# A change to a kernel

A Trainium2 kernel in Tile. Each change is traced through the code before it is run; then its result is given, and at the end why.

## The inputs

From the reference program:

~~~python
D_MODEL = 2048
BATCH = 1
SEQ = 256
DEPTH = 1
MIX_WIDTH = D_MODEL
ATTN_WIDTH = MIX_WIDTH // 2
SSM_WIDTH = MIX_WIDTH - ATTN_WIDTH
HEAD_DIM = 64
N_Q_HEADS = ATTN_WIDTH // HEAD_DIM
KV_RATIO = 8
N_KV_HEADS = N_Q_HEADS // KV_RATIO
KV_DIM = N_KV_HEADS * HEAD_DIM
WINDOW = 128
SSM_GROUP = 16
N_SSM_GROUPS = SSM_WIDTH // SSM_GROUP
STATE = 64
IN_COLS = ATTN_WIDTH + 2 * KV_DIM + SSM_WIDTH
D_FF = ((8 * D_MODEL // 3 + 255) // 256) * 256
CONV_WIDTH = 3
EPS = 1e-6
NEG = -1e30
kernel_name = "hybrid_swa_s5_convffn_sandwich_adaln"
_drawn_inputs = setup_inputs
def setup_inputs(seed: int = 0) -> dict:
    key = jax.random.key(seed)
    ks = jax.random.split(key, 32)
    nrm = jax.random.normal
    G, P, H = N_SSM_GROUPS, STATE, SSM_GROUP
    return {
        "x": nrm(ks[0], (BATCH, SEQ, D_MODEL), jnp.float32),
        "c": nrm(ks[1], (BATCH, D_MODEL), jnp.float32),
        "w_ada": nrm(ks[2], (DEPTH, D_MODEL, 6 * D_MODEL), jnp.float32) * (0.5 * D_MODEL ** -0.5),
        "b_ada": nrm(ks[3], (DEPTH, 6 * D_MODEL), jnp.float32) * 0.02,
        "g_pre_mix": 1.0 + 0.1 * nrm(ks[4], (DEPTH, D_MODEL), jnp.float32),
        "g_post_mix": 1.0 + 0.1 * nrm(ks[5], (DEPTH, D_MODEL), jnp.float32),
        "w_in": nrm(ks[6], (DEPTH, D_MODEL, IN_COLS), jnp.float32) * D_MODEL ** -0.5,
        "attn_sinks": nrm(ks[7], (DEPTH, N_Q_HEADS), jnp.float32),
        "lam_re": -0.5 + 0.01 * nrm(ks[8], (DEPTH, G, P), jnp.float32),
        "lam_im": jnp.pi * jnp.arange(P, dtype=jnp.float32)[None, None, :]
                  + 0.01 * nrm(ks[9], (DEPTH, G, P), jnp.float32),
        "log_step": jax.random.uniform(ks[10], (DEPTH, G), jnp.float32,
                                       minval=math.log(1e-3), maxval=math.log(1e-1)),
        "ssm_b_re": nrm(ks[11], (DEPTH, G, P, H), jnp.float32) * (2 * H) ** -0.5,
        "ssm_b_im": nrm(ks[12], (DEPTH, G, P, H), jnp.float32) * (2 * H) ** -0.5,
        "ssm_c_re": nrm(ks[13], (DEPTH, G, H, P), jnp.float32) * 0.5,
        "ssm_c_im": nrm(ks[14], (DEPTH, G, H, P), jnp.float32) * 0.5,
        "ssm_d": nrm(ks[15], (DEPTH, G, H), jnp.float32),
        "w_glu": nrm(ks[16], (DEPTH, SSM_WIDTH, SSM_WIDTH), jnp.float32) * SSM_WIDTH ** -0.5,
        "g_attn_out": 1.0 + 0.1 * nrm(ks[17], (DEPTH, ATTN_WIDTH), jnp.float32),
        "g_ssm_out": 1.0 + 0.1 * nrm(ks[18], (DEPTH, SSM_WIDTH), jnp.float32),
        "w_out": nrm(ks[19], (DEPTH, MIX_WIDTH, D_MODEL), jnp.float32) * MIX_WIDTH ** -0.5,
        "g_pre_ffn": 1.0 + 0.1 * nrm(ks[20], (DEPTH, D_MODEL), jnp.float32),
        "g_post_ffn": 1.0 + 0.1 * nrm(ks[21], (DEPTH, D_MODEL), jnp.float32),
        "w_up": nrm(ks[22], (DEPTH, D_MODEL, 2 * D_FF), jnp.float32) * D_MODEL ** -0.5,
        "conv_w": nrm(ks[23], (DEPTH, CONV_WIDTH, 2 * D_FF), jnp.float32) * CONV_WIDTH ** -0.5,
        "conv_b": nrm(ks[24], (DEPTH, 2 * D_FF), jnp.float32) * 0.01,
        "w_down": nrm(ks[25], (DEPTH, D_FF, D_MODEL), jnp.float32) * D_FF ** -0.5,
    }
def setup_inputs(seed=0):
    import zlib
    import numpy as np
    out = dict(_drawn_inputs(seed))
    spreads = {}
    factors = {'attn_sinks': 3.227, 'lam_re': 8.0, 'conv_b': 7.389}
    for name, (base, spread) in spreads.items():
        noise = np.random.default_rng([zlib.crc32(name.encode()), seed]).standard_normal(out[name].shape)
        drawn = base * np.exp(spread * noise) if base else spread * noise
        out[name] = __import__('jax').numpy.asarray(drawn.astype(out[name].dtype))
    for name, factor in factors.items():
        out[name] = (out[name] * factor).astype(out[name].dtype)
    return out
~~~

## The kernel

This version passes the check below.

~~~python
import math
from contextlib import ExitStack
import concourse.bass as bass
import concourse.tile as tile
from concourse import mybir
from concourse._compat import with_exitstack
F32 = mybir.dt.float32
F32R = mybir.dt.float32r
AF = mybir.ActivationFunctionType
ALU = mybir.AluOpType
AX = mybir.AxisListType
PSUM = bass.MemoryType.PSUM
DRAM = bass.MemoryType.DRAM
P = 128
D = 2048
KD = D // P
S = 256
FF = 5632
KF = FF // P
HD = 64
T = 8
NC = S // T
NQ = 32
SH = 16
EPS = 1e-6
NEG = -1e30
MAGIC = 12582912.0
TWO_PI = 2.0 * math.pi
TP1 = 6.28125
TP2 = 0.0019350051879882812
TP3 = TWO_PI - TP1 - TP2
SH_M, SC_M, GT_M, SH_F, SC_F, GT_F = range(6)
C1 = {}
_off = 0
for _n, _w in (("cT", 16), ("ident", 128), ("bT", 96), ("g_pre_mix", 16), ("g_pre_ffn", 16), ("g_post_ffn", 16),
               ("g_attn", 8), ("g_ssm", 8), ("sinks", 16), ("lam_re", 32), ("lam_im", 32), ("log_step", 32)):
    C1[_n] = (_off, _w)
    _off += _w
C1W = _off
def dap(ap, offset, dims):
    return bass.AP(tensor=ap.tensor, offset=ap.offset + offset, ap=[list(d) for d in dims])
@with_exitstack
def decoder_layer(ctx: ExitStack, tc: tile.TileContext, i, out, dbg=None, upto=99):
    nc = tc.nc
    ctx.enter_context(tc.manual_schedule(engines={mybir.EngineType.SP}))
    V, A, G, PE = nc.vector, nc.scalar, nc.gpsimd, nc.tensor
    const = ctx.enter_context(tc.tile_pool(name="const", bufs=1, reuse_waits="tile"))
    rawp = ctx.enter_context(tc.tile_pool(name="rawp", bufs=5, reuse_waits="tile"))
    keep = ctx.enter_context(tc.tile_pool(name="keep", bufs=1, reuse_waits="tile"))
    dram = ctx.enter_context(tc.tile_pool(name="dram", bufs=1, space=DRAM))
    psum = ctx.enter_context(tc.tile_pool(name="psum", bufs=1, space=PSUM))
    def bank(b, name):
        return psum.tile([P, 512], F32, tag=f"b{b}", name=name)
    cnt = [0]
    def raw(src, cols, name, q=None):
        cnt[0] += 1
        t = rawp.tile([P, 2048], F32, tag="raw", name=f"{name}_{cnt[0]}")
        (q or nc.sync).dma_start(t[:, :cols], src)
        return t
    def show(name, ap):
        if dbg is not None and name in dbg:
            nc.sync.dma_start(dbg[name], ap)
    c1 = const.tile([P, C1W], F32, name="c1")
    nc.sync.dma_start(c1, i["consts"])
    def col(name):
        o_, w_ = C1[name]
        return c1[:, o_:o_ + w_]
    ident = col("ident")
    x1 = keep.tile([P, 2, D], F32, tag="x", name="x1")
    nc.sync.dma_start(x1, i["x"])
    stat = const.tile([P, 64], F32, name="stat")
    neg_half = const.tile([P, 2], F32, name="neg_half")
    V.memset(neg_half, -0.5)
    ones = const.tile([P, P], F32, name="ones")
    V.memset(ones, 1.0)
    e_col = const.tile([P, NQ], F32, name="e_col")
    V.memset(e_col, math.e)
    csil = const.tile([P, KD], F32, name="csil")
    A.activation(csil, col("cT"), AF.Exp, scale=-1.0)
    V.tensor_scalar_add(csil, csil, 1.0)
    V.reciprocal(csil, csil)
    V.tensor_mul(csil, csil, col("cT"))
    cbc = keep.tile([P, D], F32, tag="cbc", name="cbc")
    def bcast_rows(src_cols, dst, b0):
        for n4 in range(4):
            ps = bank(b0 + n4 % 2, "ps_bc")
            for j in range(4):
                k = 4 * n4 + j
                PE.matmul(ps[:, j * P:(j + 1) * P], lhsT=src_cols[:, k:k + 1].to_broadcast([P, P]), rhs=ident,
                          start=True, stop=True)
            A.copy(dst[:, n4 * 512:(n4 + 1) * 512], ps)
    bcast_rows(csil, cbc, 6)
    ada = const.tile([P, 6 * KD], F32, name="ada")
    def ada_granule(vec, m):
        t = raw(i["w_ada"][vec, m], 2048, f"ada{vec}")
        V.tensor_tensor_reduce(t, t, cbc, 1.0, 0.0, ALU.mult, ALU.add,
                               accum_out=ada[:, vec * KD + m:vec * KD + m + 1])
    def acol(vec, m):
        return ada[:, vec * KD + m:vec * KD + m + 1]
    bp1 = const.tile([P, 6 * KD], F32, name="bp1")
    V.tensor_scalar_add(bp1, col("bT"), 1.0)
    shift = const.tile([P, 2, KD], F32, name="shift")
    scale = const.tile([P, 2, KD], F32, name="scale")
    def scale_col(which, vec, g, m):
        V.tensor_scalar(scale[:, which, m:m + 1], acol(vec, m), bp1[:, vec * KD + m:vec * KD + m + 1],
                        col(g)[:, m:m + 1], ALU.add, ALU.mult)
    def shift_col(which, vec, m):
        V.tensor_add(shift[:, which, m:m + 1], acol(vec, m), col("bT")[:, vec * KD + m:vec * KD + m + 1])
    def rstd_of(dst, sums, width, n):
        V.tensor_scalar(dst, sums, 1.0 / n, EPS, ALU.mult, ALU.add)
        G.tensor_tensor(dst, dst, neg_half[:, :width], ALU.pow)
    def act_affine(dst, src, s_, b_, *ops):
        A.activation(dst, src, AF.Identity, scale=s_, bias=b_)
    act = ctx.enter_context(tc.tile_pool(name="act", bufs=1, reuse_waits="tile"))
    s1 = ExitStack()
    p1 = s1.enter_context(tc.tile_pool(name="p1", bufs=1, reuse_waits="tile"))
    p2 = s1.enter_context(tc.tile_pool(name="p2", bufs=1, reuse_waits="tile"))
    hT = [act.tile([P, 8, S], F32, tag=f"A{j}", name=f"hT{j}") for j in range(2)]
    xn = p1.tile([P, 2, D], F32, tag="Z0", name="xn")
    for tt in range(2):
        A.activation(xn[:, tt], x1[:, tt], AF.Square, accum_out=stat[:, tt:tt + 1])
    rstd_of(stat[:, 2:4], stat[:, 0:2], 2, D)
    for tt in range(2):
        A.activation(xn[:, tt], x1[:, tt], AF.Copy, scale=stat[:, 2 + tt:3 + tt])
    for k in range(0, KD, 2):
        ps = bank(6 + (k // 2) % 2, "ps_xt")
        for kk in range(2):
            for tt in range(2):
                PE.transpose(ps[:, kk * S + tt * P:kk * S + (tt + 1) * P], xn[:, tt, (k + kk) * P:(k + kk + 1) * P], ident)
        A.copy(hT[k // 8][:, k % 8:k % 8 + 2].rearrange("p a b -> p (a b)"), ps)
    t1 = p1.tile([P, 4096], F32, tag="Z1", name="t1")
    t1o = [0]
    def tmp1(*dims):
        n = math.prod(dims)
        t = t1[:, t1o[0]:t1o[0] + n]
        t1o[0] += n
        if len(dims) > 1:
            names = "abcd"[:len(dims)]
            t = t.rearrange(f"p ({' '.join(names)}) -> p {' '.join(names)}", **dict(zip(names, dims)))
        return t
    b_in = tmp1(2, NQ, SH)
    G.dma_start(b_in, i["ssm_b"])
    b_re, b_im = b_in[:, 0], b_in[:, 1]
    lr, li = col("lam_re"), col("lam_im")
    dt, mag, ang, nn, rr, ab, sn, cs = (tmp1(NQ) for _ in range(8))
    G.tensor_tensor(dt, e_col, col("log_step"), ALU.pow)
    V.tensor_mul(mag, lr, dt)
    G.tensor_tensor(mag, e_col, mag, ALU.pow)
    V.tensor_mul(ang, li, dt)
    V.tensor_scalar(nn, ang, 1.0 / TWO_PI, MAGIC, ALU.mult, ALU.add)
    V.tensor_scalar_add(nn, nn, -MAGIC)
    V.scalar_tensor_tensor(rr, nn, -TP1, ang, ALU.mult, ALU.add)
    V.scalar_tensor_tensor(rr, nn, -TP2, rr, ALU.mult, ALU.add)
    V.scalar_tensor_tensor(rr, nn, -TP3, rr, ALU.mult, ALU.add)
    V.tensor_scalar(rr, rr, 3.1415925, -3.1415925, ALU.min, ALU.max)
    V.scalar_tensor_tensor(ab, rr, -1.0, rr, ALU.mult, ALU.max)
    half_pi = const.tile([P, 1], F32, name="half_pi")
    V.memset(half_pi, math.pi / 2)
    A.activation(sn, rr, AF.Sin)
    A.activation(cs, ab, AF.Sin, scale=-1.0, bias=half_pi)
    pw = [const.tile([P, NQ, T + 1], F32, name=f"pw{r}") for r in range(3)]
    V.memset(pw[0][:, :, 0:1], 1.0)
    V.memset(pw[1][:, :, 0:1], 0.0)
    V.tensor_mul(pw[0][:, :, 1], mag, cs)
    V.tensor_mul(pw[1][:, :, 1], mag, sn)
    ptmp = tmp1(NQ, 4)
    for n in (1, 2, 4):
        t = ptmp[:, :, :n]
        sr = pw[0][:, :, n:n + 1].to_broadcast([P, NQ, n])
        si = pw[1][:, :, n:n + 1].to_broadcast([P, NQ, n])
        zr, zi = (pw[r][:, :, 1:n + 1] for r in range(2))
        orr, oi = (pw[r][:, :, n + 1:2 * n + 1] for r in range(2))
        V.tensor_mul(orr, zr, sr)
        V.tensor_mul(t, zi, si)
        V.tensor_sub(orr, orr, t)
        V.tensor_mul(oi, zr, si)
        V.tensor_mul(t, zi, sr)
        V.tensor_add(oi, oi, t)
    V.tensor_scalar_mul(pw[2], pw[1], -1.0)
    rv = [tmp1(NQ, T) for r in range(2)]
    for j in range(T):
        for r in range(2):
            G.tensor_copy(rv[r][:, :, j], pw[r][:, :, T - j])
    den, t0, am1, fr, fi = (tmp1(NQ) for _ in range(5))
    a_re, a_im = pw[0][:, :, 1], pw[1][:, :, 1]
    V.tensor_mul(den, lr, lr)
    V.tensor_mul(t0, li, li)
    V.tensor_add(den, den, t0)
    V.reciprocal(den, den)
    V.tensor_scalar_add(am1, a_re, -1.0)
    V.tensor_mul(fr, am1, lr)
    V.tensor_mul(t0, a_im, li)
    V.tensor_add(fr, fr, t0)
    V.tensor_mul(fr, fr, den)
    V.tensor_mul(fi, a_im, lr)
    V.tensor_mul(t0, am1, li)
    V.tensor_sub(fi, fi, t0)
    V.tensor_mul(fi, fi, den)
    bb = p1.tile([P, 2, NQ, SH], F32, name="bb")
    btmp = tmp1(NQ, SH)
    frb = fr.unsqueeze(2).to_broadcast([P, NQ, SH])
    fib = fi.unsqueeze(2).to_broadcast([P, NQ, SH])
    V.tensor_mul(bb[:, 0], b_re, frb)
    V.tensor_mul(btmp, b_im, fib)
    V.tensor_sub(bb[:, 0], bb[:, 0], btmp)
    V.tensor_mul(bb[:, 1], b_im, frb)
    V.tensor_mul(btmp, b_re, fib)
    V.tensor_add(bb[:, 1], bb[:, 1], btmp)
    QN = 4
    def cmul(dst, p_re, p_im, m_re, m_im, op, tmp):
        V.tensor_mul(dst, p_re, m_re)
        V.tensor_mul(tmp, p_im, m_im)
        V.tensor_tensor(dst, dst, tmp, op)
    def bp(t):
        return t.unsqueeze(3).to_broadcast([P, QN, T, SH])
    def bm(t):
        return t.unsqueeze(2).to_broadcast([P, QN, T, SH])
    W = p1.tile([P, NQ, 2, P], F32, tag="WM", name="W")
    tmp = tmp1(QN, T, SH)
    def w_chunk(qc):
        qs = slice(qc * QN, (qc + 1) * QN)
        wt = act.tile([P, 2, QN, T, SH], F32, tag=f"B{qc % 2}", name=f"wt{qc}")
        rr_, ri_ = rv[0][:, qs], rv[1][:, qs]
        br_, bi_ = bb[:, 0, qs], bb[:, 1, qs]
        cmul(wt[:, 0], bp(rr_), bp(ri_), bm(br_), bm(bi_), ALU.subtract, tmp)
        cmul(wt[:, 1], bp(rr_), bp(ri_), bm(bi_), bm(br_), ALU.add, tmp)
        for q2 in range(QN // 2):
            ps = bank(7, "ps_wt")
            for qq in range(2):
                for r in range(2):
                    PE.transpose(ps[:, (qq * 2 + r) * P:(qq * 2 + r + 1) * P],
                                 wt[:, r, q2 * 2 + qq].rearrange("p a b -> p (a b)"), ident)
            q = qc * QN + q2 * 2
            A.copy(W[:, q:q + 2].rearrange("p a b c -> p (a b c)"), ps)
    czd = p2.tile([P, 2048], F32, tag="X", name="czd")
    c_in = czd[:, 0:1024].rearrange("p (a b c) -> p a b c", a=2, b=NQ)
    ztmp = czd[:, 1152:1664].rearrange("p (a b c) -> p a b c", a=QN, b=T)
    G.dma_start(c_in, i["ssm_c"])
    Z = []
    def z_chunk(qc):
        if qc == 0:
            Z.extend(p1.tile([P, NQ, T, SH], F32, tag=f"Z{r}", name=f"Z{r}") for r in range(2))
        qs = slice(qc * QN, (qc + 1) * QN)
        pr, pi, pn = (pw[r][:, qs, :T] for r in range(3))
        cr_, ci_ = c_in[:, 0, qs], c_in[:, 1, qs]
        cmul(Z[0][:, qs], bp(pr), bp(pi), bm(cr_), bm(ci_), ALU.subtract, ztmp)
        cmul(Z[1][:, qs], bp(pn), bp(pr), bm(cr_), bm(ci_), ALU.subtract, ztmp)
    W_AT = (2, 3, 4, 6, 7, 8, 9, 10)
    Z_AT = (11, 12, 14, 15)
    accA = [bank(b, f"accA{b}") for b in range(7)]
    for k in range(KD):
        ada_granule(SC_M, k)
        ada_granule(SH_M, k)
        wt = raw(i["w_in_a"][k], 1792, "win")
        scale_col(0, SC_M, "g_pre_mix", k)
        shift_col(0, SH_M, k)
        hk = hT[k // 8][:, k % 8]
        A.activation(hk, hk, AF.Identity, scale=scale[:, 0, k:k + 1], bias=shift[:, 0, k:k + 1])
        for ct in range(14):
            PE.matmul(accA[ct // 2][:, (ct % 2) * S:(ct % 2 + 1) * S], lhsT=wt[:, ct * P:(ct + 1) * P], rhs=hk,
                      start=(k == 0 and ct % 2 == 0), stop=(k == KD - 1), skip_group_check=True)
        if k in W_AT:
            w_chunk(W_AT.index(k))
        if k in Z_AT:
            z_chunk(Z_AT.index(k))
    wb, rw = {}, {}
    def ld_winb(k4):
        wb[k4] = raw(i["w_in_b"][k4], 2048, "winb")
    def ld_row(n):
        rw[n] = raw(i["w_row"][n], 2048, "wrow")
    accB = []
    def mm_winb(k4):
        if k4 == 0:
            accB.extend(bank(b, f"accB{b}") for b in range(2))
        wt = wb.pop(k4)
        for kk in range(4):
            k = 4 * k4 + kk
            for ct in range(4):
                PE.matmul(accB[ct // 2][:, (ct % 2) * S:(ct % 2 + 1) * S], lhsT=wt[:, kk * 512 + ct * P:kk * 512 + (ct + 1) * P],
                          rhs=hT[k // 8][:, k % 8], start=(k == 0 and ct % 2 == 0), stop=(k == KD - 1), skip_group_check=True)
    cpad = p2.tile([P, KD, 32], F32, name="cpad")
    G.memset(cpad, 0.0)
    G.tensor_copy(cpad[:, :, 0], csil)
    g1r = const.tile([P, 512], F32, name="g1r")
    rowps = []
    def mm_row(k):
        if k == 0:
            rowps.append(bank(4, "rowps"))
        t = rw.pop(k)
        for j in range(4):
            PE.matmul(rowps[0][32 * j:32 * j + 32, :], lhsT=cpad[:, k], rhs=t[:, j * 512:(j + 1) * 512], start=(k == 0),
                      stop=(k == KD - 1), tile_position=(0, 32 * j), skip_group_check=True)
        if k == KD - 1:
            bg = raw(i["bg_row"], 1024, "bg")
            V.scalar_tensor_tensor(g1r, rowps[0], 1.0, bg[:, :512], ALU.add, ALU.add)
            V.tensor_mul(g1r, g1r, bg[:, 512:1024])
    ld_winb(0)
    ld_winb(1)
    uT = act.tile([P, 8, T, NC], F32, tag="B0", name="uT")
    ud = dram.tile([8, T, SH, 8, NC], F32, name="ud")
    U = act.tile([P, 64, NC], F32, tag="B1", name="U")
    for b in range(4):
        (A.copy if b % 2 == 0 else V.tensor_copy)(
            uT[:, 2 * b:2 * b + 2], accA[b].rearrange("p (m c j) -> p m j c", m=2, j=T))
        for m in (2 * b, 2 * b + 1):
            nc.sync.dma_start(ud[m].rearrange("j h g c -> (h g) j c"), uT[:, m])
    kT = p2.tile([P, S], F32, name="kT")
    vT = p2.tile([P, S], F32, name="vT")
    A.copy(kT, accA[4][:, :S])
    A.copy(vT, accA[4][:, S:])
    mm_winb(0)
    vtok = p2.tile([P, 2, P], F32, name="vtok")
    ps = bank(4, "ps_vt")
    for tt in range(2):
        PE.transpose(ps[:, tt * P:(tt + 1) * P], vT[:, tt * P:(tt + 1) * P], ident)
    A.copy(vtok.rearrange("p a b -> p (a b)"), ps[:, :2 * P])
    ld_winb(2)
    for b in range(4):
        nc.sync.dma_start(U[:, 16 * b:16 * b + 16].rearrange("p (m g) c -> p m (g c)", m=2),
                          ud[2 * b:2 * b + 2].rearrange("m j h g c -> (j h) m (g c)"))
    ld_winb(3)
    for qc in range(len(Z_AT), 8):
        z_chunk(qc)
    mm_winb(1)
    ld_row(0)
    ld_row(1)
    Vs = p2.tile([P, NQ, 2, NC], F32, tag="V", name="Vs")
    for vb in range(4):
        ps = bank((7, 2, 3, 7)[vb], "ps_v")
        for q8 in range(8):
            q = vb * 8 + q8
            for r in range(2):
                o_ = (q8 * 2 + r) * NC
                for g2 in range(2):
                    PE.matmul(ps[g2 * HD:(g2 + 1) * HD, o_:o_ + NC], lhsT=W[:, q, r, g2 * HD:(g2 + 1) * HD],
                              rhs=U[:, 2 * q + g2], start=True, stop=True, tile_position=(0, HD * g2),
                              skip_group_check=True)
        A.copy(Vs[:, vb * 8:vb * 8 + 8].rearrange("p q r c -> p (q r c)"), ps)
    X = p2.tile([P, NQ, 2, NC], F32, tag="X", name="X")
    V.memset(X[:, :, :, 0:1], 0.0)
    V.tensor_copy(X[:, :, :, 1], Vs[:, :, :, 0])
    a8 = p2.tile([P, 2, NQ, 2], F32, name="a8")
    for r in range(2):
        G.tensor_copy(a8[:, 0, :, r], pw[0][:, :, T])
        G.tensor_copy(a8[:, 1, :, r], pw[2 - r][:, :, T])
    st1 = p2.tile([P, NQ, 2], F32, name="st1")
    st2 = p2.tile([P, NQ, 2], F32, name="st2")
    def scan(c0, c1):
        for c in range(c0, c1):
            V.tensor_mul(st1, X[:, :, :, c], a8[:, 0])
            V.tensor_mul(st2, X[:, :, ::-1, c], a8[:, 1])
            V.tensor_add(st1, st1, Vs[:, :, :, c])
            V.tensor_add(X[:, :, :, c + 1], st1, st2)
    t2 = p1.tile([P, 8192], F32, tag="WM", name="t2")
    bd = t2[:, 0:2048].rearrange("p (a b c) -> p a b c", a=2, b=NQ)
    kd = t2[:, 4096:5120].rearrange("p (a b) -> p a b", a=T)
    dd = t2[:, 5120:5248].rearrange("p (a b) -> p a b", a=T)
    G.dma_start(dd, i["d_diag"])
    G.memset(bd, 0.0)
    for g2 in range(2):
        A.copy(bd[g2 * HD:(g2 + 1) * HD, :, :, g2 * SH:(g2 + 1) * SH], bb[g2 * HD:(g2 + 1) * HD])
    def k_half(half):
        ps = bank((2, 3)[half], "ps_k")
        for q8 in range(4):
            for r in range(2):
                for q4 in range(4):
                    q = (half * 4 + q8) * 4 + q4
                    PE.matmul(ps[q4 * 32:(q4 + 1) * 32, q8 * P:(q8 + 1) * P], lhsT=bd[:, r, q],
                              rhs=Z[r][:, q].rearrange("p a b -> p (a b)"), start=(r == 0), stop=(r == 1),
                              tile_position=(0, 32 * q4), skip_group_check=True)
        hs = slice(half * 4, half * 4 + 4)
        A.copy(kd[:, hs].rearrange("p a b -> p (a b)"), ps)
        V.tensor_add(kd[:, hs, :SH], kd[:, hs, :SH], dd[:, hs])
    scan(1, 6)
    k_half(0)
    k_half(1)
    scan(6, 12)
    kdd = dram.tile([T, P, P], F32, name="kdd")
    nc.sync.dma_start(kdd.rearrange("a p b -> p a b"), kd)
    mm_winb(2)
    ld_row(2)
    ld_row(3)
    mm_row(0)
    M = p1.tile([P, 64, P], F32, tag="WM", name="M")
    G.memset(M[:, :32], 0.0)
    G.memset(M[:, 32:], 0.0)
    for ii in range(T):
        nc.sync.dma_start(M[ii * SH:(ii + 1) * SH, :, ii * SH:],
                          dap(kdd, 0, [[P, SH], [SH * P, 64], [1, P - ii * SH]]))
    mm_winb(3)
    scan(12, NC - 1)
    for n in range(4, 10):
        ld_row(n)
        mm_row(n - 3)
    qT = act.tile([P, 8, S], F32, tag="A0", name="qT")
    for b, src in enumerate((accA[5], accA[6], accB[0], accB[1])):
        (V.tensor_copy if b % 2 else A.copy)(qT[:, 2 * b:2 * b + 2].rearrange("p a b -> p (a b)"), src)
    X2 = [p2.tile([P, NQ // 2, 2, 2, NC], F32, tag="V", name="X2a"), act.tile([P, NQ // 2, 2, 2, NC], F32, tag="B0", name="X2b")]
    for half in range(2):
        G.memset(X2[half], 0.0)
        for g2 in range(2):
            rows = slice(g2 * HD, (g2 + 1) * HD)
            A.copy(X2[half][rows, :, :, g2], X[rows, half * 16:half * 16 + 16])
    zy = p2.tile([P, 2, T, 8, SH], F32, tag="X", name="zy")
    for yb in range(4):
        ps = bank((7, 3)[yb % 2], "ps_y")
        for n4 in range(4):
            n = yb * 4 + n4
            cs_ = slice(n4 * P, (n4 + 1) * P)
            for g4 in range(4):
                PE.matmul(ps[32 * g4:32 * g4 + 32, cs_], lhsT=U[:, 4 * n + g4], rhs=M[:, 4 * n + g4], start=True, stop=False,
                          tile_position=(0, 32 * g4), skip_group_check=True)
            for r in range(2):
                for q2 in range(2):
                    q = 2 * n + q2
                    PE.matmul(ps[HD * q2:HD * q2 + HD, cs_], lhsT=X2[q // 16][:, q % 16, r].rearrange("p a b -> p (a b)"),
                              rhs=Z[r][:, q].rearrange("p a b -> p (a b)"), start=False, stop=(r == 1),
                              tile_position=(0, HD * q2), skip_group_check=True)
        n8 = (yb % 2) * 4
        A.activation(zy[:, yb // 2, :, n8:n8 + 4].rearrange("p j n h -> p n j h"),
                     ps.rearrange("p (n j h) -> p n j h", n=4, j=T), AF.Gelu_apprx_tanh)
        ld_row(10 + yb)
        mm_row(7 + yb)
    zT = act.tile([P, 2, 4, NC, T], F32, tag="B1", name="zT")
    def z_part(n):
        ps = bank((7, 3)[n % 2], "ps_z")
        for jj in range(4):
            PE.transpose(ps[:, jj * P:(jj + 1) * P], zy[:, n // 2, (n % 2) * 4 + jj].rearrange("p a b -> p (a b)"), ident)
        for jj in range(4):
            (A.copy if jj % 2 else V.tensor_copy)(
                zT[:, n // 2, :, :, (n % 2) * 4 + jj], ps[:, jj * P:(jj + 1) * P].rearrange("p (a b) -> p a b", a=4))
    mask = p2.tile([P, 3 * P], F32, name="mask")
    G.dma_start(mask, i["mask"])
    ast = p2.tile([P, 16, 6], F32, name="ast")
    prob = {}
    pso = {}
    def att_scores(n):
        hp, h2 = n // 2, n % 2
        hd = hp + 8 * h2
        rows = slice(h2 * HD, (h2 + 1) * HD)
        pss = bank(h2, "ps_s")
        PE.matmul(pss[:, :P], lhsT=qT[rows, hp, :P], rhs=kT[rows, :P], start=True, stop=True)
        PE.matmul(pss[:, P:3 * P], lhsT=qT[rows, hp, P:], rhs=kT[rows, :], start=True, stop=True)
        s_ = p2.tile([P, 3 * P], F32, tag="s", name="s_", bufs=4)
        V.scalar_tensor_tensor(s_, pss[:, :3 * P], HD ** -0.5, mask, ALU.mult, ALU.add)
        st = ast[:, hd]
        sink = col("sinks")[:, hd:hd + 1]
        V.reduce_max(st[:, 0:1], s_[:, :P], axis=AX.X)
        V.reduce_max(st[:, 1:2], s_[:, P:], axis=AX.X)
        V.tensor_scalar(st[:, 0:2], st[:, 0:2], sink, -1.0, ALU.max, ALU.mult)
        A.activation(s_[:, :P], s_[:, :P], AF.Exp, bias=st[:, 0:1], accum_out=st[:, 2:3])
        A.activation(s_[:, P:], s_[:, P:], AF.Exp, bias=st[:, 1:2], accum_out=st[:, 3:4])
        A.activation(st[:, 4:6], st[:, 0:2], AF.Exp, bias=sink)
        V.tensor_add(st[:, 2:4], st[:, 2:4], st[:, 4:6])
        V.reciprocal(st[:, 2:4], st[:, 2:4])
        V.tensor_scalar_mul(s_[:, :P], s_[:, :P], st[:, 2:3])
        V.tensor_scalar_mul(s_[:, P:], s_[:, P:], st[:, 3:4])
        prob[n] = s_
    def att_values(n):
        hp, h2 = n // 2, n % 2
        rows = slice(h2 * HD, (h2 + 1) * HD)
        s_ = prob.pop(n)
        psp = bank((2, 5)[h2], "ps_p")
        for b in range(3):
            PE.transpose(psp[:, b * P:(b + 1) * P], s_[:, b * P:(b + 1) * P], ident)
        pT = p2.tile([P, 3 * P], F32, tag="pT", name="pT", bufs=2)
        A.copy(pT, psp[:, :3 * P])
        if h2 == 0:
            pso[hp] = bank(6, "ps_o")
        cp = dict(tile_position=(0, h2 * HD), skip_group_check=True)
        o = pso[hp]
        PE.matmul(o[rows, :P], lhsT=vtok[:, 0, rows], rhs=pT[:, :P], start=True, stop=True, **cp)
        PE.matmul(o[rows, P:S], lhsT=vtok[:, 0, rows], rhs=pT[:, P:2 * P], start=True, stop=False, **cp)
        PE.matmul(o[rows, P:S], lhsT=vtok[:, 1, rows], rhs=pT[:, 2 * P:], start=False, stop=True, **cp)
        if h2 == 1:
            A.copy(qT[:, hp], pso.pop(hp)[:, :S])
    LAG = 2
    for n in range(16 + LAG):
        if n < 2:
            ld_row(14 + n)
        if n < 16:
            att_scores(n)
        if n < 5:
            mm_row(11 + n)
        if 1 <= n < 5:
            z_part(n - 1)
        if n >= LAG:
            att_values(n - LAG)
        if n >= 4 and n % 2 == 0:
            ada_granule(SC_F, n // 2 - 2)
    att = qT
    def split(hi, lo, src):
        A.copy(hi, src)
        V.tensor_sub(lo, src, hi.bitcast(F32))
    def rms_rows(pools, ps, name):
        ms, r0, t = (p_.tile([P, S], F32, tag=tag, bufs=bufs, name=f"rms_{name}") for p_, tag, bufs in pools)
        V.tensor_scalar(ms, ps, 1.0 / 1024, EPS, ALU.mult, ALU.add)
        A.activation(r0, ms, AF.Sqrt)
        V.reciprocal(r0, r0)
        V.tensor_mul(t, r0, r0)
        V.tensor_mul(t, t, ms)
        V.tensor_scalar(t, t, -0.5, 1.5, ALU.mult, ALU.add)
        V.tensor_mul(r0, r0, t)
        return r0
    psq = bank(4, "psq_a")
    for m in range(8):
        sq = p2.tile([P, S], F32, tag="pT", name="sqa", bufs=2)
        A.activation(sq, att[:, m], AF.Square)
        PE.matmul(psq[:, :S], lhsT=ones, rhs=sq, start=(m == 0), stop=(m == 7))
    r_att = rms_rows(((p2, "s", 4), (p2, "kT", 1), (p2, "s", 4)), psq[:, :S], "att")
    mh = [None, None]
    ml = [None, None]
    mh[0] = act.tile([P, 8, S], F32R, tag="A1", name="mh0")
    ml[0] = act.tile([P, 8, S], F32R, tag="B0", name="ml0")
    for m in range(8):
        V.scalar_tensor_tensor(att[:, m], att[:, m], col("g_attn")[:, m:m + 1], r_att, ALU.mult, ALU.mult)
        if m % 4 == 3:
            sl = slice(m - 3, m + 1)
            split(mh[0][:, sl], ml[0][:, sl], att[:, sl])
    s1.close()
    s2 = ExitStack()
    hilo = [s2.enter_context(tc.tile_pool(name="hilo", bufs=4, reuse_waits="tile"))]
    def hl(src, name, cols=1024):
        h = hilo[0].tile([P, 1024], F32R, tag="hi", name=f"h_{name}")
        l = hilo[0].tile([P, 1024], F32R, tag="lo", name=f"l_{name}")
        split(h[:, :cols], l[:, :cols], src)
        return h, l
    p3 = s2.enter_context(tc.tile_pool(name="p3", bufs=1, reuse_waits="tile"))
    zh = p3.tile([P, 8, S], F32R, name="zh")
    zl = p3.tile([P, 8, S], F32R, name="zl")
    zf = zT.rearrange("p n m c j -> p (n m) (c j)")
    for m in range(0, 8, 2):
        split(zh[:, m:m + 2], zl[:, m:m + 2], zf[:, m:m + 2])
    ssm = p3.tile([P, 8, S], F32, name="ssm")
    psq = bank(7, "psq_s")
    for c2 in range(4):
        wg = raw(i["w_glu"][c2], 2048, "wglu")
        for cc in range(2):
            ct = 2 * c2 + cc
            wh, wl = hl(wg[:, cc * 1024:(cc + 1) * 1024], "glu")
            ps = bank(ct % 4, "ps_g")
            n = 0
            for k in range(8):
                for l_, r_ in ((wh, zh), (wh, zl), (wl, zh)):
                    PE.matmul(ps[:, :S], lhsT=l_[:, k * P:(k + 1) * P], rhs=r_[:, k], start=(n == 0), stop=(n == 23))
                    n += 1
            sg = p3.tile([P, S], F32, tag="sg", name="sg", bufs=2)
            A.activation(sg, ps[:, :S], AF.Sigmoid)
            V.tensor_mul(ssm[:, ct], sg, zf[:, ct])
            sq = p3.tile([P, S], F32, tag="sq", name="sqs", bufs=2)
            A.activation(sq, ssm[:, ct], AF.Square)
            PE.matmul(psq[:, :S], lhsT=ones, rhs=sq, start=(ct == 0), stop=(ct == 7), skip_group_check=True)
    G1 = p3.tile([P, D], F32, name="G1")
    for j in range(4):
        ps = bank(4 + j % 2, "ps_g1")
        PE.matmul(ps, lhsT=ident[:, 32 * j:32 * j + 1].to_broadcast([P, P]), rhs=g1r, start=True, stop=True)
        A.copy(G1[:, j * 512:(j + 1) * 512], ps)
    r_ssm = rms_rows(((p3, "rms0", 1), (p3, "rms1", 1), (p3, "rms2", 1)), psq[:, :S], "ssm")
    mh[1] = act.tile([P, 8, S], F32R, tag="A0", name="mh1")
    ml[1] = act.tile([P, 8, S], F32R, tag="B1", name="ml1")
    for m in range(8):
        V.scalar_tensor_tensor(ssm[:, m], ssm[:, m], col("g_ssm")[:, m:m + 1], r_ssm, ALU.mult, ALU.mult)
        if m % 2:
            split(mh[1][:, m - 1:m + 1], ml[1][:, m - 1:m + 1], ssm[:, m - 1:m + 1])
    show("mh0", mh[0].bitcast(F32))
    show("mh1", mh[1].bitcast(F32))
    def proj_tokens(acc, kk, nk, hi, lo, wh, wl, half, tts=(0, 1)):
        for tt in tts:
            tk = slice(tt * P, (tt + 1) * P)
            for a_, b_, first, last in ((hi, wh, True, False), (hi, wl, False, False), (lo, wh, False, True)):
                for n2 in range(2):
                    PE.matmul(acc[tt * 4 + half * 2 + n2], lhsT=a_[:, tk], rhs=b_[:, n2 * 512:(n2 + 1) * 512],
                              start=(kk == 0 and first), stop=(kk == nk - 1 and last))
    TAIL = 2
    acc = [bank(b, f"mix{b}") for b in range(8)]
    held = []
    for k in range(KD):
        wo = raw(i["w_out"][k], 2048, "wout")
        for half in range(2):
            wh, wl = hl(wo[:, half * 1024:(half + 1) * 1024], "wout")
            args = (acc, k, KD, mh[k // 8][:, k % 8], ml[k // 8][:, k % 8], wh, wl, half)
            if k < KD - TAIL:
                proj_tokens(*args)
            else:
                held.append(args)
        ada_granule(SH_F, k)
        if k < 9:
            ada_granule(SC_F, 7 + k)
        shift_col(1, SH_F, k)
    for k in range(KD):
        scale_col(1, SC_F, "g_pre_ffn", k)
    for tt in range(2):
        for args in held:
            proj_tokens(*args, tts=(tt,))
    def finish_rows(pool, tt, acc, Gr, dst, o):
        cnt[0] += 1
        prod = rawp.tile([P, D], F32, tag="raw", name=f"prod_{cnt[0]}")
        for n in range(4):
            sl = slice(n * 512, (n + 1) * 512)
            junk = pool.tile([P, 512], F32, tag="junk", name="junk", bufs=1)
            A.activation(junk, acc[tt * 4 + n], AF.Square, accum_out=stat[:, o + n:o + n + 1])
            V.tensor_mul(prod[:, sl], acc[tt * 4 + n], Gr[:, sl])
        V.reduce_sum(stat[:, o + 4:o + 5], stat[:, o:o + 4], axis=AX.X)
        rstd_of(stat[:, o + 5:o + 6], stat[:, o + 4:o + 5], 1, D)
        for n in range(4):
            sl = slice(n * 512, (n + 1) * 512)
            V.scalar_tensor_tensor(dst[:, tt, sl], prod[:, sl], stat[:, o + 5:o + 6], x1[:, tt, sl], ALU.mult, ALU.add)
    hx = [(0, "A1"), (1, "A0")], [(0, "B0"), (1, "B1")]
    h2h = [act.tile([P, 8, S], F32R, tag=t, name=f"h2h{t}") for t in ("A1", "A0")]
    h2l = [act.tile([P, 8, S], F32R, tag=t, name=f"h2l{t}") for t in ("B0", "B1")]
    for tt in range(2):
        finish_rows(p3, tt, acc, G1, x1, 8 + 16 * tt)
        o = 16 + 16 * tt
        for n in range(4):
            junk = p3.tile([P, 512], F32, tag="junk", name="junk", bufs=1)
            A.activation(junk, x1[:, tt, n * 512:(n + 1) * 512], AF.Square, accum_out=stat[:, o + n:o + n + 1])
        V.reduce_sum(stat[:, o + 4:o + 5], stat[:, o:o + 4], axis=AX.X)
        rstd_of(stat[:, o + 5:o + 6], stat[:, o + 4:o + 5], 1, D)
        diag = p3.tile([P, P], F32, tag="diag", name="diag", bufs=2)
        V.tensor_scalar_mul(diag, ident, stat[:, o + 5:o + 6])
        for k4 in range(4):
            ps = bank(tt * 4 + k4, "ps_x2")
            for kk in range(4):
                k = k4 * 4 + kk
                PE.matmul(ps[:, kk * P:(kk + 1) * P], lhsT=x1[:, tt, k * P:(k + 1) * P], rhs=diag, start=True, stop=True)
            hf = p3.tile([P, 4, P], F32, tag="hf", name="hf", bufs=2)
            for kk in range(4):
                k = k4 * 4 + kk
                (V.tensor_scalar if kk % 2 else act_affine)(hf[:, kk], ps[:, kk * P:(kk + 1) * P], scale[:, 1, k:k + 1],
                                                            shift[:, 1, k:k + 1], ALU.mult, ALU.add)
            ks = slice((k4 * 4) % 8, (k4 * 4) % 8 + 4)
            tk = slice(tt * P, (tt + 1) * P)
            split(h2h[k4 // 2][:, ks, tk], h2l[k4 // 2][:, ks, tk], hf)
    show("x1", x1)
    show("h2", h2h[0].bitcast(F32))
    s2.close()
    if upto <= 3:
        return
    hilo[0] = ctx.enter_context(tc.tile_pool(name="hilo2", bufs=4, reuse_waits="tile"))
    p4 = ctx.enter_context(tc.tile_pool(name="p4", bufs=1, reuse_waits="tile"))
    ffa = p4.tile([P, KF, S], F32, name="ffa")
    cw = p4.tile([P, 2, KF, 4], F32, name="cw")
    G.dma_start(cw, i["conv"])
    def up_tile(f, vg):
        wu = raw(i["w_up"][f, vg], 2048, "wup")
        ps = bank((2 * f + vg) % 6, "ps_u")
        n = 0
        for half in range(2):
            wh, wl = hl(wu[:, half * 1024:(half + 1) * 1024], "wup")
            for k in range(8):
                for l_, r_ in ((wh, h2h), (wh, h2l), (wl, h2h)):
                    PE.matmul(ps[:, :S], lhsT=l_[:, k * P:(k + 1) * P], rhs=r_[half][:, k], start=(n == 0), stop=(n == 47))
                    n += 1
        w_ = cw[:, vg, f]
        y = p4.tile([P, S], F32, tag=f"y{vg}", name=f"y{vg}", bufs=2)
        A.activation(y, ps[:, :S], AF.Identity, scale=w_[:, 2:3], bias=w_[:, 3:4])
        V.scalar_tensor_tensor(y[:, 1:], ps[:, :S - 1], w_[:, 1:2], y[:, 1:], ALU.mult, ALU.add)
        V.scalar_tensor_tensor(y[:, 2:], ps[:, :S - 2], w_[:, 0:1], y[:, 2:], ALU.mult, ALU.add)
        return y
    for f in range(KF):
        yv = up_tile(f, 0)
        yg = up_tile(f, 1)
        A.activation(yg, yg, AF.Gelu_apprx_tanh)
        V.tensor_mul(ffa[:, f], yg, yv)
        if 4 <= f < 4 + KD:
            ada_granule(GT_F, f - 4)
    show("ffa", ffa)
    if upto <= 4:
        return
    g2c = p4.tile([P, KD], F32, name="g2c")
    V.tensor_add(g2c, ada[:, GT_F * KD:], bp1[:, GT_F * KD:])
    V.tensor_mul(g2c, g2c, col("g_post_ffn"))
    G2 = p4.tile([P, D], F32, name="G2")
    bcast_rows(g2c, G2, 6)
    acc = [bank(b, f"dn{b}") for b in range(8)]
    held = []
    for f in range(KF):
        wd = raw(i["w_down"][f], 2048, "wdn")
        fh = p4.tile([P, S], F32R, tag="fh", name="fh", bufs=3)
        fl = p4.tile([P, S], F32R, tag="fl", name="fl", bufs=3)
        split(fh, fl, ffa[:, f])
        for half in range(2):
            wh, wl = hl(wd[:, half * 1024:(half + 1) * 1024], "wdn")
            args = (acc, f, KF, fh, fl, wh, wl, half)
            if f < KF - TAIL:
                proj_tokens(*args)
            else:
                held.append(args)
    for tt in range(2):
        for args in held:
            proj_tokens(*args, tts=(tt,))
        finish_rows(p4, tt, acc, G2, x1, 48 + 8 * tt)
        nc.sync.dma_start(out[tt * P:(tt + 1) * P], x1[:, tt])
def _layout(x, c, w_ada, b_ada, g_pre_mix, g_post_mix, w_in, attn_sinks, lam_re, lam_im, log_step, ssm_b_re, ssm_b_im,
            ssm_c_re, ssm_c_im, ssm_d, w_glu, g_attn_out, g_ssm_out, w_out, g_pre_ffn, g_post_ffn, w_up, conv_w, conv_b,
            w_down):
    import numpy as np
    a = {}
    f32 = np.float32
    def cols(v):
        return v.reshape(-1, P).T
    def state(v):
        return v.reshape(NQ, 2, HD).transpose(1, 2, 0).reshape(P, NQ)
    pair = np.concatenate([np.concatenate([np.arange(HD) + h * HD for h in (m, m + 8)]) for m in range(8)])
    feat = np.arange(1024).reshape(8, 8, SH).transpose(0, 2, 1).reshape(-1)
    zfeat = (np.arange(2)[:, None, None, None] * 32 + np.arange(4)[None, :, None, None]
             + np.arange(8)[None, None, :, None] * 4) * SH + np.arange(SH)
    zfeat = zfeat.reshape(-1)
    parts = {
        "cT": cols(c[0]), "ident": np.eye(P, dtype=f32), "bT": cols(b_ada[0]), "g_pre_mix": cols(g_pre_mix[0]),
        "g_pre_ffn": cols(g_pre_ffn[0]), "g_post_ffn": cols(g_post_ffn[0]), "g_attn": cols(g_attn_out[0][pair]),
        "g_ssm": cols(g_ssm_out[0][zfeat]), "sinks": np.broadcast_to(attn_sinks[0][None], (P, 16)),
        "lam_re": state(lam_re[0]), "lam_im": state(lam_im[0]),
        "log_step": state(np.broadcast_to(log_step[0][:, None], (64, HD))),
    }
    a["consts"] = np.concatenate([parts[n] for n in C1], axis=1)
    a["x"] = x[0].reshape(2, P, D).transpose(1, 0, 2)
    a["w_ada"] = w_ada[0].T.reshape(6, KD, P, D)
    w = w_in[0]
    wq, wk, wv, wu = w[:, :1024][:, pair], w[:, 1024:1152], w[:, 1152:1280], w[:, 1280:]
    wu = wu[:, feat]
    a["w_in_a"] = np.concatenate([wu, wk, wv, wq[:, :512]], axis=1).reshape(KD, P, 1792)
    def state4(v):
        return v.reshape(NQ, 2, HD, SH).transpose(1, 2, 0, 3).reshape(P, 1, NQ, SH)
    a["ssm_b"] = np.concatenate([state4(v) for v in (ssm_b_re[0], ssm_b_im[0])], axis=1)
    a["ssm_c"] = np.concatenate([state4(v.transpose(0, 2, 1)) for v in (ssm_c_re[0], ssm_c_im[0])], axis=1)
    d = np.zeros((64, SH, SH), f32)
    d[:, np.arange(SH), np.arange(SH)] = ssm_d[0]
    a["d_diag"] = d.reshape(T, P, SH).transpose(1, 0, 2)
    a["w_in_b"] = wq[:, 512:].reshape(4, 4, P, 512).transpose(0, 2, 1, 3).reshape(4, P, 2048)
    qi, kj = np.arange(P)[:, None], np.arange(P)[None, :]
    own, prev = np.where(kj <= qi, 0.0, NEG), np.where(kj > qi, 0.0, NEG)
    a["mask"] = np.concatenate([own, prev, own], axis=1).astype(f32)
    a["w_row"] = w_ada[0][:, GT_M * D:(GT_M + 1) * D].reshape(KD, P, D)
    bg = np.zeros((P, 2, 512), f32)
    bg[::32, 0] = b_ada[0][2 * D:3 * D].reshape(4, 512)
    bg[::32, 1] = g_post_mix[0].reshape(4, 512)
    a["bg_row"] = bg.reshape(P, 1024)
    wg = w_glu[0][zfeat][:, zfeat]
    a["w_glu"] = wg.reshape(8, P, 4, 2, P).transpose(2, 1, 3, 0, 4).reshape(4, P, 2048)
    rows = np.concatenate([pair, 1024 + zfeat])
    a["w_out"] = w_out[0][rows].reshape(KD, P, D)
    a["w_up"] = w_up[0].reshape(KD, P, 2, KF, P).transpose(3, 2, 1, 0, 4).reshape(KF, 2, P, 2048)
    cv = np.concatenate([conv_w[0], conv_b], axis=0)
    a["conv"] = cv.reshape(4, 2, KF, P).transpose(3, 1, 2, 0)
    a["w_down"] = w_down[0].reshape(KF, P, D)
    return {k: np.ascontiguousarray(v) for k, v in a.items()}
def kernel(**inputs):
    import concourse.bacc as bacc
    import numpy as np
    from concourse.bass_utils import run_bass_kernel_spmd
    nc = bacc.Bacc("TRN2", target_bir_lowering=False, num_devices=1)
    arrays, args = {}, {}
    for name, a in _layout(**{k: np.asarray(v) for k, v in inputs.items()}).items():
        arrays[f"in_{name}_dram"] = a
        args[name] = nc.dram_tensor(f"in_{name}_dram", a.shape, mybir.dt.from_np(a.dtype), kind="ExternalInput").ap()
    out = nc.dram_tensor("out_0_dram", (S, D), F32, kind="ExternalOutput").ap()
    with tile.TileContext(nc, schedule_with_timeline_sim=True) as tc:
        decoder_layer(tc, args, out)
    r = run_bass_kernel_spmd(nc, [arrays], core_ids=[0])
    return r.results[0]["out_0_dram"].reshape(1, S, D)
~~~

## The check

Each version is built for the chip and then run in the instruction-level simulator with its race detector on. The run must end, and the outputs must be finite and agree with the reference within bounds. A version can fail by a data race, a semaphore race, a deadlock, NaN or inf, wrong values, a read of memory that it has not written, or a refusal by the build. The simulator fills memory that was never written with NaN and refuses most reads of bytes that still belong to an earlier tile. Tile gives a tile its slot at its first write; tiles of one tag take their slots in the order in which the code first writes them, while other ready work may be reordered; a deadlock over slots is found when the kernel is built.

## Change 1, to the kernel above

~~~diff
--- before.py
+++ after.py
@@ -196,7 +196,7 @@
     V.tensor_mul(t0, am1, li)
     V.tensor_sub(fi, fi, t0)
     V.tensor_mul(fi, fi, den)
-    bb = p1.tile([P, 2, NQ, SH], F32, name="bb")
+    bb = p1.tile([P, 2, NQ, SH], F32, tag="bb", name="bb")
     btmp = tmp1(NQ, SH)
     frb = fr.unsqueeze(2).to_broadcast([P, NQ, SH])
     fib = fi.unsqueeze(2).to_broadcast([P, NQ, SH])
@@ -249,13 +249,14 @@
     Z_AT = (11, 12, 14, 15)
     accA = [bank(b, f"accA{b}") for b in range(7)]
     for k in range(KD):
-        ada_granule(SC_M, k)
-        ada_granule(SH_M, k)
-        wt = raw(i["w_in_a"][k], 1792, "win")
-        scale_col(0, SC_M, "g_pre_mix", k)
-        shift_col(0, SH_M, k)
         hk = hT[k // 8][:, k % 8]
-        A.activation(hk, hk, AF.Identity, scale=scale[:, 0, k:k + 1], bias=shift[:, 0, k:k + 1])
+        with tc.high_priority():
+            ada_granule(SC_M, k)
+            ada_granule(SH_M, k)
+            wt = raw(i["w_in_a"][k], 1792, "win")
+            scale_col(0, SC_M, "g_pre_mix", k)
+            shift_col(0, SH_M, k)
+            A.activation(hk, hk, AF.Identity, scale=scale[:, 0, k:k + 1], bias=shift[:, 0, k:k + 1])
         for ct in range(14):
             PE.matmul(accA[ct // 2][:, (ct % 2) * S:(ct % 2 + 1) * S], lhsT=wt[:, ct * P:(ct + 1) * P], rhs=hk,
                       start=(k == 0 and ct % 2 == 0), stop=(k == KD - 1), skip_group_check=True)
@@ -267,7 +268,7 @@
     def ld_winb(k4):
         wb[k4] = raw(i["w_in_b"][k4], 2048, "winb")
     def ld_row(n):
-        rw[n] = raw(i["w_row"][n], 2048, "wrow")
+        rw[n] = raw(i["w_row"][n // KD, n % KD], 2048, "wrow")
     accB = []
     def mm_winb(k4):
         if k4 == 0:
@@ -283,17 +284,25 @@
     G.tensor_copy(cpad[:, :, 0], csil)
     g1r = const.tile([P, 512], F32, name="g1r")
     rowps = []
-    def mm_row(k):
+    def mm_row(n):
+        k = n % KD
         if k == 0:
             rowps.append(bank(4, "rowps"))
-        t = rw.pop(k)
+        t = rw.pop(n)
+        ps = rowps[-1]
         for j in range(4):
-            PE.matmul(rowps[0][32 * j:32 * j + 32, :], lhsT=cpad[:, k], rhs=t[:, j * 512:(j + 1) * 512], start=(k == 0),
+            PE.matmul(ps[32 * j:32 * j + 32, :], lhsT=cpad[:, k], rhs=t[:, j * 512:(j + 1) * 512], start=(k == 0),
                       stop=(k == KD - 1), tile_position=(0, 32 * j), skip_group_check=True)
-        if k == KD - 1:
-            bg = raw(i["bg_row"], 1024, "bg")
-            V.scalar_tensor_tensor(g1r, rowps[0], 1.0, bg[:, :512], ALU.add, ALU.add)
-            V.tensor_mul(g1r, g1r, bg[:, 512:1024])
+        if n == 2 * KD - 1:
+            s2r = rawp.tile([P, 2048], F32, tag="raw", name="s2r")
+            A.copy(s2r[:, :512], ps)
+            pc = bank(4, "ps_s2")
+            for j in range(4):
+                PE.matmul(pc[:, j * 4:j * 4 + 4], lhsT=s2r[:, j * P:(j + 1) * P], rhs=ident[:, 0:P:32], start=True, stop=True)
+            V.tensor_copy(ada[:, SC_F * KD:(SC_F + 1) * KD].rearrange("p (a b) -> p b a", a=4),
+                          pc[:, :KD].rearrange("p (b a) -> p b a", b=4))
+        elif k == KD - 1:
+            A.copy(g1r, ps)
     ld_winb(0)
     ld_winb(1)
     uT = act.tile([P, 8, T, NC], F32, tag="B0", name="uT")
@@ -304,26 +313,19 @@
             uT[:, 2 * b:2 * b + 2], accA[b].rearrange("p (m c j) -> p m j c", m=2, j=T))
         for m in (2 * b, 2 * b + 1):
             nc.sync.dma_start(ud[m].rearrange("j h g c -> (h g) j c"), uT[:, m])
+    for b in range(4):
+        nc.sync.dma_start(U[:, 16 * b:16 * b + 16].rearrange("p (m g) c -> p m (g c)", m=2),
+                          ud[2 * b:2 * b + 2].rearrange("m j h g c -> (j h) m (g c)"))
+    ld_winb(2)
+    ld_winb(3)
+    for n in range(3):
+        ld_row(n)
     kT = p2.tile([P, S], F32, name="kT")
     vT = p2.tile([P, S], F32, name="vT")
     A.copy(kT, accA[4][:, :S])
     A.copy(vT, accA[4][:, S:])
-    mm_winb(0)
-    vtok = p2.tile([P, 2, P], F32, name="vtok")
-    ps = bank(4, "ps_vt")
-    for tt in range(2):
-        PE.transpose(ps[:, tt * P:(tt + 1) * P], vT[:, tt * P:(tt + 1) * P], ident)
-    A.copy(vtok.rearrange("p a b -> p (a b)"), ps[:, :2 * P])
-    ld_winb(2)
-    for b in range(4):
-        nc.sync.dma_start(U[:, 16 * b:16 * b + 16].rearrange("p (m g) c -> p m (g c)", m=2),
-                          ud[2 * b:2 * b + 2].rearrange("m j h g c -> (j h) m (g c)"))
-    ld_winb(3)
     for qc in range(len(Z_AT), 8):
         z_chunk(qc)
-    mm_winb(1)
-    ld_row(0)
-    ld_row(1)
     Vs = p2.tile([P, NQ, 2, NC], F32, tag="V", name="Vs")
     for vb in range(4):
         ps = bank((7, 2, 3, 7)[vb], "ps_v")
@@ -351,14 +353,13 @@
             V.tensor_mul(st2, X[:, :, ::-1, c], a8[:, 1])
             V.tensor_add(st1, st1, Vs[:, :, :, c])
             V.tensor_add(X[:, :, :, c + 1], st1, st2)
-    t2 = p1.tile([P, 8192], F32, tag="WM", name="t2")
-    bd = t2[:, 0:2048].rearrange("p (a b c) -> p a b c", a=2, b=NQ)
-    kd = t2[:, 4096:5120].rearrange("p (a b) -> p a b", a=T)
-    dd = t2[:, 5120:5248].rearrange("p (a b) -> p a b", a=T)
+    bd = act.tile([P, 2, NQ, 2 * SH], F32, tag="B0", name="bd")
+    dd = p2.tile([P, T, SH], F32, name="dd")
     G.dma_start(dd, i["d_diag"])
     G.memset(bd, 0.0)
     for g2 in range(2):
         A.copy(bd[g2 * HD:(g2 + 1) * HD, :, :, g2 * SH:(g2 + 1) * SH], bb[g2 * HD:(g2 + 1) * HD])
+    kd = p1.tile([P, T, P], F32, tag="bb", name="kd")
     def k_half(half):
         ps = bank((2, 3)[half], "ps_k")
         for q8 in range(4):
@@ -371,27 +372,31 @@
         hs = slice(half * 4, half * 4 + 4)
         A.copy(kd[:, hs].rearrange("p a b -> p (a b)"), ps)
         V.tensor_add(kd[:, hs, :SH], kd[:, hs, :SH], dd[:, hs])
-    scan(1, 6)
+    M = p1.tile([P, 64, P], F32, tag="WM", name="M")
+    for n in range(4):
+        G.memset(M[:, n * 16:n * 16 + 16], 0.0)
+    scan(1, NC - 1)
+    mm_winb(0)
+    mm_winb(1)
     k_half(0)
     k_half(1)
-    scan(6, 12)
     kdd = dram.tile([T, P, P], F32, name="kdd")
     nc.sync.dma_start(kdd.rearrange("a p b -> p a b"), kd)
+    vtok = p2.tile([P, 2, P], F32, name="vtok")
+    ps = bank(4, "ps_vt")
+    for tt in range(2):
+        PE.transpose(ps[:, tt * P:(tt + 1) * P], vT[:, tt * P:(tt + 1) * P], ident)
+    A.copy(vtok.rearrange("p a b -> p (a b)"), ps[:, :2 * P])
     mm_winb(2)
-    ld_row(2)
-    ld_row(3)
-    mm_row(0)
-    M = p1.tile([P, 64, P], F32, tag="WM", name="M")
-    G.memset(M[:, :32], 0.0)
-    G.memset(M[:, 32:], 0.0)
+    mm_winb(3)
+    for n in range(3, 6):
+        ld_row(n)
     for ii in range(T):
         nc.sync.dma_start(M[ii * SH:(ii + 1) * SH, :, ii * SH:],
                           dap(kdd, 0, [[P, SH], [SH * P, 64], [1, P - ii * SH]]))
-    mm_winb(3)
-    scan(12, NC - 1)
-    for n in range(4, 10):
+    for n in range(6, 9):
         ld_row(n)
-        mm_row(n - 3)
+        mm_row(n - 6)
     qT = act.tile([P, 8, S], F32, tag="A0", name="qT")
     for b, src in enumerate((accA[5], accA[6], accB[0], accB[1])):
         (V.tensor_copy if b % 2 else A.copy)(qT[:, 2 * b:2 * b + 2].rearrange("p a b -> p (a b)"), src)
@@ -419,8 +424,6 @@
         n8 = (yb % 2) * 4
         A.activation(zy[:, yb // 2, :, n8:n8 + 4].rearrange("p j n h -> p n j h"),
                      ps.rearrange("p (n j h) -> p n j h", n=4, j=T), AF.Gelu_apprx_tanh)
-        ld_row(10 + yb)
-        mm_row(7 + yb)
     zT = act.tile([P, 2, 4, NC, T], F32, tag="B1", name="zT")
     def z_part(n):
         ps = bank((7, 3)[n % 2], "ps_z")
@@ -476,18 +479,17 @@
             A.copy(qT[:, hp], pso.pop(hp)[:, :S])
     LAG = 2
     for n in range(16 + LAG):
-        if n < 2:
-            ld_row(14 + n)
         if n < 16:
             att_scores(n)
-        if n < 5:
-            mm_row(11 + n)
-        if 1 <= n < 5:
-            z_part(n - 1)
         if n >= LAG:
             att_values(n - LAG)
-        if n >= 4 and n % 2 == 0:
-            ada_granule(SC_F, n // 2 - 2)
+        if n in (8, 9, 10, 11):
+            z_part(n - 8)
+        for m in (2 * n, 2 * n + 1):
+            if m + 9 < 32:
+                ld_row(m + 9)
+            if m + 3 < 32:
+                mm_row(m + 3)
     att = qT
     def split(hi, lo, src):
         A.copy(hi, src)
@@ -550,6 +552,9 @@
             sq = p3.tile([P, S], F32, tag="sq", name="sqs", bufs=2)
             A.activation(sq, ssm[:, ct], AF.Square)
             PE.matmul(psq[:, :S], lhsT=ones, rhs=sq, start=(ct == 0), stop=(ct == 7), skip_group_check=True)
+    bg = raw(i["bg_row"], 1024, "bg")
+    V.scalar_tensor_tensor(g1r, g1r, 1.0, bg[:, :512], ALU.add, ALU.add)
+    V.tensor_mul(g1r, g1r, bg[:, 512:1024])
     G1 = p3.tile([P, D], F32, name="G1")
     for j in range(4):
         ps = bank(4 + j % 2, "ps_g1")
@@ -584,8 +589,6 @@
             else:
                 held.append(args)
         ada_granule(SH_F, k)
-        if k < 9:
-            ada_granule(SC_F, 7 + k)
         shift_col(1, SH_F, k)
     for k in range(KD):
         scale_col(1, SC_F, "g_pre_ffn", k)
@@ -731,7 +734,7 @@
     qi, kj = np.arange(P)[:, None], np.arange(P)[None, :]
     own, prev = np.where(kj <= qi, 0.0, NEG), np.where(kj > qi, 0.0, NEG)
     a["mask"] = np.concatenate([own, prev, own], axis=1).astype(f32)
-    a["w_row"] = w_ada[0][:, GT_M * D:(GT_M + 1) * D].reshape(KD, P, D)
+    a["w_row"] = w_ada[0].reshape(KD, P, 6, D).transpose(2, 0, 1, 3)[[GT_M, SC_F]]
     bg = np.zeros((P, 2, 512), f32)
     bg[::32, 0] = b_ada[0][2 * D:3 * D].reshape(4, 512)
     bg[::32, 1] = g_post_mix[0].reshape(4, 512)
~~~

### Trace

1. Hunks in order.
- `bb` gets `tag="bb"` in p1.
- The k loop wraps the ada granules, the `win` load, `scale_col`, `shift_col` and the `hk` activation in `tc.high_priority()`.
- `ld_row(n)` indexes `w_row[n // KD, n % KD]`, n in 0..31.
- `mm_row(n)`: two groups in bank 4. n=15 copies to `g1r`. n=31 takes a "raw" tile `s2r` and a bank 4 tile `pc`, then writes `ada[:, SC_F*16:...]`.
- The U loads, `ld_winb(2)`, `ld_winb(3)` and `ld_row(0..2)` move up; `mm_winb(0)`, `mm_winb(1)` and `vtok` move down.
- `t2` goes: `bd` to act tag B0, `dd` to p2, `kd` to p1 tag "bb".
- `M` (tag WM) is memset earlier; `scan` runs whole; the `kdd` store, `ld_row(3..5)`, the M loads, then `ld_row(6..8)` with `mm_row(0..2)`.
- Row work leaves the yb loop.
- The attention loop issues `ld_row(m+9)`, `mm_row(m+3)`; `z_part` moves to n=8..11.
- The `bg` fix-up of `g1r` moves after the GLU loop.
- The SC_F granules go; `w_row` becomes [2, KD, P, D].

2. Tag "raw" has `bufs=5`. A slot is taken at a tile's first write, in code order, and is freed once all reads and writes of that tile have finished. Write order after the k loop: winb0, winb1, winb2, winb3, row0, row1, row2, row3, and so on. The k loop tiles are all consumed inside the loop, so winb0..3 and row0 fill the five slots. row1 needs one release, row2 two. The first readers are `mm_winb(0)` and `mm_winb(1)`.

3. Can `mm_winb(0)` and `mm_winb(1)` run while the row1 load waits on `nc.sync`? They read winb0/1 (issued earlier), `hT`, and write `accB` in banks 0 and 1. Those banks are released by the `uT` copies of `accA[0]`, `accA[1]`, which need only the k loop. Ahead of them in PE code order stand the `ps_v` matmuls. These read `W` and `U`; the U loads are now written before `ld_winb(2)`. Nothing there needs a DMA written after row1, so rows 1 and 2 get the slots of winb0 and winb1.

4. Next on `nc.sync`: the `kdd` store, which needs `kd` from `k_half`. `k_half` needs `bd` (B0, after `uT` is released by the `ud` stores), `Z`, banks 2 and 3, and the "bb" slot (after the `bd` copies read `bb`). All are available. Then `ld_row(3)` and `ld_row(4)`: live tiles are winb2, winb3, row0, row1, row2. `mm_winb(2)` and `mm_winb(3)` free two slots, taken by row3 and row4. Live set: row0..row4, five of five.

5. `ld_row(5)` needs a sixth release, and only `mm_row(0)` can give it, since it is the sole reader of row0. What does `mm_row(0)` need? `cpad`, row0, and bank 4 (`rowps`), written after `ps_vt`, which `A.copy(vtok...)` releases. It reads neither `M` nor any later DMA. In PE code order it follows `mm_winb(3)` directly, because only DMAs lie between. So `mm_row(0)` runs and row5 loads; the M loads queue behind it without a cycle.

6. The loop `for n in range(6, 9): ld_row(n); mm_row(n - 6)`. Row r takes the release of row r-5. Row6 needs `mm_row(1)`, row7 `mm_row(2)`, row8 `mm_row(3)`. The code writes `ld_row(6)` before `mm_row(1)`, yet `mm_row(1)` needs only row1 and bank 4, and stands on another engine. Rows 6 and 7 therefore load. Row8 waits for `mm_row(3)`, written in attention trip n=0 after `att_scores(0)`. Between them PE has the `ps_y` matmuls, which read `M`. The M loads are written before `ld_row(6)`, so they are not behind row8. `mask` comes by `G.dma_start`. No cycle forms here.

7. Attention loop. Trip n=0: m=0 gives `ld_row(9)`, `mm_row(3)`; m=1 gives `ld_row(10)`, `mm_row(4)`. Row9 needs `mm_row(4)`, which needs row4, long loaded. In general `mm_row(j)` needs row j, which needs `mm_row(j-5)`, always an earlier group member. Trip n=6: m=12 gives `mm_row(15)` and the `g1r` copy; m=13 gives `mm_row(16)`, a new `rowps` in bank 4 after that copy. Last load: m=22 (n=11), `ld_row(31)`, needing `mm_row(26)` at m=23. Last matmul: m=28 (n=14), `mm_row(31)`. Every key 0..31 is put in `rw` before its pop, the load leading by six. The lead of six exceeds the five slots, but it only stalls the sync queue, and no other sync DMA is written in this loop.

8. `s2r` takes a "raw" slot after row31 in write order; it needs the release of row27, given at m=24. `A.copy(s2r[:, :512], ps)` reads all 128 partitions. The four column tiles wrote partitions 32j..32j+31 with `start=(k == 0)` per quadrant, and rows other than 32j are zero through `G.memset(cpad, 0.0)`. Only columns 0..511 of `s2r` are read (`j * P:(j + 1) * P`, j<4), all written.

9. Index check. `ps[32J, c]` is feature J·512+c. With `rhs=ident[:, 0:P:32]`, `pc[p, 4j+J] = s2r[32J, 128j+p]`, feature (4J+j)·128+p. The destination view "p (a b) -> p b a" addresses column 4a+b; the source "p (b a)" addresses column 4b+a, so b=j, a=J, and ada column 4J+j gets the right feature. The four matmuls each have `start=True, stop=True`; the Trainium skill, PSUM page, says such a start clears bits, not data, so earlier columns survive. The strided moving operand is a plain element step along the partition. The copy has 4-byte operands and one PSUM input. `scale_col` adds `bp1` later, as for a granule, so no bias is lost or doubled.

10. Bank 4 order: `accA[4]`, `ps_vt`, `rowps`, `rowps`, `pc`, `psq_a`. The attention loop uses banks 0, 1, 2, 5, 6, and `z_part` 7 and 3, so none meets the open row group. `pc` is released by the copy into `ada` before `psq_a`.

11. `w_row`: `reshape(KD, P, 6, D).transpose(2, 0, 1, 3)[[GT_M, SC_F]]` yields [vec, k, p, d], contraction rows on partitions, matching `cpad[:, k]`. `g1r` becomes (g1r + 1 + bias)·gain before the `G1` matmuls read it.

12. Tags and space. B0 order: wt chunks, `uT`, `bd` (8192 bytes, the slot size), `X2b`, released in turn by `k_half`. `kd` is 4096 bytes like `bb`, fully written by two halves. WM holds `W` then `M`, 32768 bytes; the memsets wait for the `ps_v` matmuls, and the `bd` memset ahead on GpSimd needs only the `ud` stores. Growth is `dd`, 512 bytes; the total is not summed. `zy` (tag X) stays live until n=11 with no later X tile. `hT[0]` is released by `mm_winb(1)` before `qT` is written.

13. Weighing. No fault is certain. The riskiest place is the "raw" ring, loaded six ahead with five slots on a manually scheduled sync queue. It closes because the row matmuls of `mm_row` need only `rw.pop(n)`, `cpad` and bank 4, and the M loads precede `ld_row(6)`. A build-time deadlock remains possible; a refusal over `tc.high_priority()` or space ranks lower. The forecast is a pass.

Verdict before the run: it passes the check (chance of passing: 66 in 100).

### Result

The version passed the check.

## Why change 1 passed

A near version deadlocked:

~~~text
DeadlockException: Deadlock detected!
Tile wrow_74_1751 (needed by I-1752, InstDMACopy from kernel.py::58) is waiting for a slot of tag 'raw' of pool 'rawp' (bufs=5); all of that tag's slots are held by wrow_69_1646, wrow_70_1677, wrow_71_1683, wrow_72_1714, wrow_73_1720.
Tile rowps_1763 (needed by I-1764, InstMatmult from kernel.py::294) is waiting for a slot of tag 'b4' of pool 'psum' (bufs=1); all of that tag's slots are held by rowps_1353.
Tile sqa_2142 (needed by I-2143, InstActivation from kernel.py::512) is waiting for a slot of tag 'pT' of pool 'p2' (bufs=2); all of that tag's slots are held by sqa_2136, sqa_2139.
[cut]
~~~

From that version to this one:

~~~diff
--- before.py
+++ after.py
@@ -303,7 +303,5 @@
                           pc[:, :KD].rearrange("p (b a) -> p b a", b=4))
         elif k == KD - 1:
-            bg = raw(i["bg_row"], 1024, "bg")
-            V.scalar_tensor_tensor(g1r, rowps[0], 1.0, bg[:, :512], ALU.add, ALU.add)
-            V.tensor_mul(g1r, g1r, bg[:, 512:1024])
+            A.copy(g1r, ps)
     ld_winb(0)
     ld_winb(1)
@@ -555,4 +553,7 @@
             A.activation(sq, ssm[:, ct], AF.Square)
             PE.matmul(psq[:, :S], lhsT=ones, rhs=sq, start=(ct == 0), stop=(ct == 7), skip_group_check=True)
+    bg = raw(i["bg_row"], 1024, "bg")
+    V.scalar_tensor_tensor(g1r, g1r, 1.0, bg[:, :512], ALU.add, ALU.add)
+    V.tensor_mul(g1r, g1r, bg[:, 512:1024])
     G1 = p3.tile([P, D], F32, name="G1")
     for j in range(4):
~~~

The tight place is tag "raw" (`bufs=5`), loaded six rows ahead of `mm_row`. The deciding rule is Tile's slot order, as the check states it: tiles of one tag are first written in code order, so row r gets a slot only after `mm_row(r-5)`.

In trip n=6, m=13 writes `ld_row(22)` and then `mm_row(16)`, which needs bank 4 from the first `rowps`. Here `A.copy(g1r, ps)` frees that bank with no "raw" slot. `mm_row(16)` and `mm_row(17)` then run and row22 loads.

The near version freed the bank only through `V.scalar_tensor_tensor(g1r, rowps[0], 1.0, bg[:, :512], ...)`. There `bg` stood between row21 and row22. Rows 16 to 20 fill the five slots, row21 waits, `bg` waits behind it, bank 4 stays held, and `mm_row(16)` never frees row16. The message fits: `wrow_74_1751` waits on five `wrow` tiles, and `rowps_1763` waits on `rowps_1353`. Counting `raw` calls gives 48 in the k loop and 4 winb, so `wrow_69` is row16 and `wrow_74` is row21. The message excerpt does not name `bg`; its part comes from the code.

The original kernel has the same `bg` lines, but with one row group: no later row waited on bank 4. The simulator pass settles nothing about the chip (not run).

The trace in hindsight. The forecast was right, and step 7 decided it: it put `mm_row(16)` in "a new `rowps` in bank 4 after that copy". Step 13 named the "raw" ring as the riskiest place. Neither step said that the copy takes no "raw" slot, which is what separates this version from the deadlocked one. Step 11 treated the moved `bg` lines as arithmetic only. Step 5 has one false number: by the count of step 2, `ld_row(5)` needs the fifth release, not a sixth, since rows 1 to 4 took the four winb slots. Its conclusion, that `mm_row(0)` gives that release, holds. Steps 5 and 6 assumed that PE work written later runs while the sync queue waits. Step 12 left space unsummed. The pass settles both, along with the doubt over `tc.high_priority()`.

To carry over. When loads into a slot ring run further ahead than the ring has slots, and their consumer opens a second group in a single-slot PSUM tag, check that the instruction freeing the first group needs no new tile from that ring.
